# A change to a kernel

A Trainium2 kernel in Tile. Each change is traced through the code before it is run; then its result is given, and at the end why.

## The inputs

From the reference program:

~~~python
D_MODEL = 1024
BATCH = 1
SEQ = 256
DEPTH = 2
N_EVEN = (DEPTH + 1) // 2
N_ODD = DEPTH // 2
D_FF = 2816
NORM_EPS = 1e-6
ATTN_HEADS = 8
HEAD_DIM = 64
ATTN_WIDTH = ATTN_HEADS * HEAD_DIM
ROT_DIM = HEAD_DIM // 4
ROPE_THETA = 500000.0
MOBA_BLOCK = 256
MOBA_TOPK = 3
MOBA_Q_CHUNK = 32
LRU_WIDTH = 512
LRU_HEADS = 8
LRU_HEAD_DIM = LRU_WIDTH // LRU_HEADS
LRU_CONV = 4
LRU_C = 8.0
AB_IN = 3 * ATTN_WIDTH + 2 * LRU_WIDTH
AB_OUT = ATTN_WIDTH + LRU_WIDTH
SC_WIDTH = D_MODEL
SC_CONV = 3
D_MIX = D_MODEL
S5_WIDTH = D_MIX // 2
S5_GROUP_CH = 16
S5_GROUPS = S5_WIDTH // S5_GROUP_CH
S5_STATE = 64
S5_CHUNK = 128
GLA_WIDTH = D_MIX - S5_WIDTH
GLA_HEADS = 4
GLA_DK = GLA_WIDTH // 2
GLA_HEAD_K = GLA_DK // GLA_HEADS
GLA_HEAD_V = GLA_WIDTH // GLA_HEADS
GLA_GATE_RANK = 16
GLA_GATE_TAU = 16.0
GLA_CHUNK = 64
IN_SPLITS = (S5_WIDTH, S5_WIDTH + GLA_DK, S5_WIDTH + 2 * GLA_DK, S5_WIDTH + 2 * GLA_DK + GLA_WIDTH, S5_WIDTH + 2 * GLA_DK + 2 * GLA_WIDTH)
N_EXPERTS = 8
def setup_inputs(seed=0):
    out = dict(first_inputs(seed))
    for name, value in second_inputs(seed + 1).items():
        if name != "x":
            out[name + "_2"] = value
    return out
def setup_inputs(seed=0):
    import zlib
    import numpy as np
    out = dict(_drawn_inputs(seed))
    spreads = {}
    factors = {'lru_gate_a_b': 7.186,
     'lru_gate_x_b': 7.593,
     'mod_b_2': 3.749,
     's5_lam_re_2': 64.0,
     's5_lam_im_2': 29.344,
     's5_log_dt_2': 32.472,
     's5_b_re_2': 33.512,
     's5_b_im_2': 43.824,
     's5_c_re_2': 46.816,
     's5_c_im_2': 40.544,
     's5_b_glu_2': 51.32,
     'gla_b_alpha_2': 8.0,
     'gla_head_gain_2': 5.431,
     'moe_b_router_2': 4.804,
     'ln_ffn_b_2': 3.464}
    for name, (base, spread) in spreads.items():
        noise = np.random.default_rng([zlib.crc32(name.encode()), seed]).standard_normal(out[name].shape)
        drawn = base * np.exp(spread * noise) if base else spread * noise
        out[name] = jnp.asarray(drawn.astype(out[name].dtype))
    for name, factor in factors.items():
        out[name] = (out[name] * factor).astype(out[name].dtype)
    return out
~~~

## The kernel

This version passes the check below. Parts that the changes do not touch are left out, as marked.

~~~python
import math
from contextlib import ExitStack
import concourse.bass as bass
import concourse.tile as tile
from concourse import mybir
from concourse._compat import with_exitstack
from concourse.masks import make_identity
F32 = mybir.dt.float32
F32R = mybir.dt.float32r
I32 = mybir.dt.int32
BF16 = mybir.dt.bfloat16
AF = mybir.ActivationFunctionType
OP = mybir.AluOpType
AX = mybir.AxisListType
D = 1024
S = 256
KT = 8
DFF = 2816
# ... lines 19 to 23 left out
class Kern:
    def __init__(self, ctx, tc, I):
        self.tc, self.nc, self.I, self.ctx = tc, tc.nc, I, ctx
        p = lambda name, **kw: ctx.enter_context(tc.tile_pool(name=name, **kw))
        self.const = p("const", bufs=1)
        self.wp = p("weights", bufs=1)
        self.res = p("resid", bufs=1)
        self.act = p("act", bufs=1)
        self.small = p("small", bufs=4)
        self.prep = p("prep", bufs=1)
        self.dram = p("dram", bufs=1, space=bass.MemoryType.DRAM)
        self.ps = p("psum", bufs=1, space=bass.MemoryType.PSUM)
        nc = self.nc
        self.later = []
        self.ready, self.hold, self.hold_for = {}, (), 0
        self.C = {}
        self.x = [self.res.tile([128, D], F32, name="x%d" % t) for t in range(2)]
        self.C["pre"] = self.const.tile([128, 2, 3, 8], F32, name="pre")
        nc.sync.dma_start(self.x[0], I["x"][0:128, :])
        nc.sync.dma_start(self.C["pre"], I["pre"])
        gate = [I["f1g"][0, c] for c in range(2)]
        self.ahead(gate[:1], 4)
        nc.sync.dma_start(self.x[1], I["x"][128:256, :])
        self.ahead(gate[1:], 2)
        self.ident = self.const.tile([128, 128], F32, name="ident")
        make_identity(nc, self.ident)
# ... lines 50 to 60 left out
    def mm(self):
        return self.ps.tile([128, 512], F32, name="mm", tag="mm", bufs=3)
    def tr(self):
        return self.ps.tile([128, 512], F32, name="tr", tag="tr", bufs=1)
    def f4(self, name, dt=F32, shape=(128, 4, S)):
        return self.act.tile(list(shape), dt, name=name, tag="f4", bufs=12)
    def f2(self, name, shape=(128, 512), dt=F32):
        return self.act.tile(list(shape), dt, name=name, tag="f2", bufs=9)
    def weights(self, src, split=True, cols=2048, parts=1):
# ... lines 70 to 73 left out
        raw = self.wp.tile([128, 2048], F32, name="raw", tag="raw", bufs=4)[:, :cols]
        n = cols // parts
        cuts = [slice(n * i, n * i + n) for i in range(parts)]
# ... lines 77 to 80 left out
        hi = self.wp.tile([128, 2048], F32R, name="whi", tag="whi", bufs=4)[:, :cols]
        lo = self.wp.tile([128, 2048], F32R, name="wlo", tag="wlo", bufs=4)[:, :cols]
        with ExitStack() as st:
            if self.hold_for:
                self.hold_for -= 1
                for ins in self.hold:
                    st.enter_context(tc.issue_after(ins.ins))
            for c in cuts:
                nc.scalar.activation(hi[:, c], raw[:, c], AF.Copy)
                nc.vector.tensor_tensor(lo[:, c], raw[:, c], hi[:, c], op=OP.subtract)
        return hi, lo
    def ahead(self, srcs, parts=1):
        for src in srcs:
            self.ready[(src.tensor.name, src.offset)] = self.weights(src, parts=parts)
    def mm3(self, out, a, b, start, stop, **kw):
        mm = self.nc.tensor.matmul
        mm(out, lhsT=a[0], rhs=b[0], start=start, stop=False, **kw)
        mm(out, lhsT=a[0], rhs=b[1], start=False, stop=False, **kw)
        mm(out, lhsT=a[1], rhs=b[0], start=False, stop=stop, **kw)
    def rsqrt(self, v, n=1, factor=1.0):
        nc = self.nc
        y = self.small.tile([128, 8, n], F32, name="rsq", tag="rsq%d" % n)
        it = self.small.tile([128, n], I32, name="rsi", tag="rsi%d" % n)
        nc.vector.tensor_scalar(it, v.bitcast(I32), 1, None, op0=OP.logical_shift_right)
        nc.vector.tensor_scalar(y[:, 0].bitcast(I32), it, -1, 0x5F3759DF, op0=OP.mult, op1=OP.add)
# ... lines 106 to 116 left out
    def urgent(self):
        return self.tc.high_priority(offset=400)
    def mean_square(self, src):
        junk = self.act.tile([128, 1024], BF16, name="junk", tag="junk", bufs=1)
        ss = self.small.tile([128, 2], F32, name="ss", tag="ss")
        for h in range(2):
            s = slice(512 * h, 512 * h + 512)
            self.nc.scalar.activation(junk[:, s], src[:, s], AF.Square, scale=1.0 / 32, accum_out=ss[:, h:h + 1])
        return ss
    def rms_scale(self, src):
        ss = self.mean_square(src)
        v = self.small.tile([128, 1], F32, name="ssv", tag="ssv")
        self.nc.vector.tensor_scalar(v, ss[:, 0:1], ss[:, 1:2], RMS_EPS, op0=OP.add, op1=OP.add)
        return self.rsqrt(v)
    def row(self, src):
        g = self.f4("grow", shape=(128, 1024))
        self.nc.sync.dma_start(g, bass.AP(tensor=src.tensor, offset=src.offset, ap=[[0, 128], [1, 1024]]))
        return g
    def xt_tiles(self):
        return [[self.f4(n + str(h), F32R) for n in ("xth", "xtl")] for h in range(2)]
    def transposed(self, src, t, xt, gcols, bcols=None):
        nc = self.nc
        for half in range(2):
            p = self.tr()
            for i in range(4):
                k = 4 * half + i
                nc.tensor.transpose(p[:, 128 * i:128 * i + 128], src[:, 128 * k:128 * k + 128], self.ident)
            xg = self.f2("xg", (128, 4, 128))
            nc.vector.tensor_tensor(xg, p.rearrange("p (k s) -> p k s", k=4),
                                    gcols[:, 4 * half:4 * half + 4].unsqueeze(2).to_broadcast([128, 4, 128]),
                                    op=OP.mult)
            if bcols is not None:
                nc.vector.tensor_tensor(xg, xg, bcols[:, 4 * half:4 * half + 4].unsqueeze(2).to_broadcast([128, 4, 128]),
                                        op=OP.add)
            hi = xt[half][0][:, :, 128 * t:128 * t + 128]
            lo = xt[half][1][:, :, 128 * t:128 * t + 128]
            self.hold = (nc.scalar.activation(hi, xg, AF.Copy),
                         nc.vector.tensor_tensor(lo, xg, hi, op=OP.subtract))
        self.hold_for = 4
    def rows_times(self, xt, width, chunks, out, mid=None, apart=False):
        per = 2048 // width
        ps = [self.mm() for _ in range(2)]
        def one(t, c, w):
            for i in range(per):
                k = c * per + i
                cols = slice(i * width, (i + 1) * width)
                self.mm3(ps[t][:, :width], [x[:, k % 4, 128 * t:128 * t + 128] for x in xt[k // 4]],
                         (w[0][:, cols], w[1][:, cols]), k == 0, k == KT - 1)
        if apart:
            ws = [self.weights(ch) for ch in chunks]
            for t in range(2):
                for c, w in enumerate(ws):
                    one(t, c, w)
        else:
            for c, ch in enumerate(chunks):
# ... lines 172 to 174 left out
                if mid is not None and c == 0:
                    mid()
        with self.urgent():
            for t in range(2):
                out(t, ps[t][:, :width])
    def ffn(self, xt, scales, gate, up, down, dff, ahead=()):
        nc = self.nc
        accs = [self.acc() for _ in range(2)]
        blks = blocks_of(dff)
        span = lambda j: (KT * blks[j][0] // 2048, KT * blks[j][1] // 2048)
        def do_gate(j, mid=None):
            ci, n = span(j)
            sg = {}
            def put(t, p):
                sg[t] = self.f2("sg")[:, :blks[j][1]]
                nc.scalar.activation(sg[t], p, AF.Silu, scale=scales[t] if scales else 1.0)
            self.rows_times(xt, blks[j][1], [gate[ci + i] for i in range(n)], put, mid, apart=j == 0)
# ... lines 192 to 214 left out
        end = len(blks) - 1
# ... lines 216 to 229 left out
        lhs, src = todo[0]
# ... lines 231 to 235 left out
    def down(self, accs, units, first, last):
# ... lines 237 to 241 left out
        for t, h, u, i in order:
            lhs, w = units[u]
            cols = slice(1024 * i + 512 * h, 1024 * i + 512 * h + 512)
# ... lines 245 to 254 left out
    def out_proj(self, lhs, chunks, ahead=()):
        accs = [self.acc() for _ in range(2)]
        self.downs(accs, [(lhs[2 * c:2 * c + 2], ch) for c, ch in enumerate(chunks)], True, ahead)
        return accs
    def post_norm(self, accs, grow, factor, rows=None):
# ... lines 260 to 286 left out
    def cols_of(self, xt, chunks, out):
        ps = [self.mm() for _ in range(2)]
        for c, ch in enumerate(chunks):
            hi, lo = self.weights(ch)
            for b in range(4):
                o = ps[b // 2][:, 256 * (b % 2):256 * (b % 2) + 256]
                for i in range(4):
                    k = 4 * c + i
                    cols = slice(512 * i + 128 * b, 512 * i + 128 * b + 128)
# ... lines 296 to 300 left out
    def split_to(self, dst, src):
        return (self.nc.scalar.activation(dst[0], src, AF.Copy),
                self.nc.vector.tensor_tensor(dst[1], src, dst[0], op=OP.subtract))
# ... lines 304 to 321 left out
    def mixer_attn_lru(self, xt, scales, C, ahead=()):
        nc, I = self.nc, self.I
# ... lines 324 to 332 left out
        cols = C["lru"]
        gates = self.f4("gates", shape=(128, 2, 4, 128))
# ... lines 335 to 353 left out
        for w in range(2):
            for bb in range(2):
                p = self.mm()
                for b2 in range(2):
# ... lines 358 to 360 left out
                    nc.scalar.activation(ri[w][:, b], p[:, 256 * b2:256 * b2 + 256], AF.Tanh,
                                         bias=C["hbias"][:, 4 * w + b:4 * w + b + 1], scale=0.5)
# ... lines 363 to 406 left out
        accs = [self.acc() for _ in range(2)]
        for c in range(2):
            self.down(accs, [([[a[:, 2 * c + i] for a in rec] for i in range(2)], self.weights(I["abo"][2 + c]))], c == 0, False)
        with self.urgent():
            for hq in range(2):
                pt0 = [self.f2("pt0", (128, 2, S)) for _ in range(2)]
                pt1 = [self.f2("pt1", (128, 2, 128)) for _ in range(2)]
                for t in range(2):
                    w = 128 * (t + 1)
                    for s in range(2):
# ... lines 417 to 422 left out
                        sc = self.f2("sc", (128, 2, S))[:, :, :w]
# ... lines 424 to 426 left out
                        mx = self.small.tile([128, 2], F32, name="mx")
                        nc.vector.tensor_reduce(mx, sc, axis=AX.X, op=OP.max, negate=True)
                        sm = self.small.tile([128, 2], F32, name="sm")
# ... lines 430 to 457 left out
        self.hold_for = 2 + len(ahead)
# ... lines 459 to 472 left out
    def mixer_conv(self, xt, scales, C, ahead=()):
        nc, I = self.nc, self.I
# ... lines 475 to 477 left out
        for half in range(2):
# ... lines 479 to 500 left out
    def first_block(self, stages=None):
        nc, I, tc = self.nc, self.I, self.tc
        C = self.C
        C["rope"] = self.const.tile([128, 2, 32], F32, name="rope")
        nc.sync.dma_start(C["rope"], I["rope"])
        C["lru"] = self.const.tile([128, 32], F32, name="lru")
        nc.sync.dma_start(C["lru"], I["lru"])
        C["cconv"] = self.const.tile([128, 24], F32, name="cconv")
        nc.sync.dma_start(C["cconv"], I["cconv"])
        C["hbias"] = self.const.tile([128, 8], F32, name="hbias")
        nc.vector.tensor_scalar(C["hbias"], C["lru"][:, 20:28], 0.5, None, op0=OP.mult)
        C["causal"] = self.const.tile([128, 256], F32, name="causal")
        nc.vector.memset(C["causal"], 0.0)
        nc.gpsimd.affine_select(C["causal"][:, 128:256], C["causal"][:, 128:256], pattern=[[-1, 128]], base=0,
                                channel_multiplier=1, compare_op=OP.is_ge, fill=-1e30)
        for l in range(2):
            for part in range(3):
                if stages is not None and (l, part) not in stages:
                    continue
                grow = self.row(I["post"][l, part])
                after = {(0, 0): I["abi"][6:], (0, 1): I["f2g"][0], (0, 2): I["f1g"][1], (1, 0): I["cwi"][4:],
                         (1, 1): I["f2g"][1], (1, 2): I["win"][0]}[l, part]
                nxt = [after[c] for c in range(after.shape[0])][:2]
                xt = self.xt_tiles()
                with self.urgent():
                    for t in range(2):
                        self.transposed(self.x[t], t, xt, C["pre"][:, l, part])
                    scales = [self.rms_scale(self.x[t]) for t in range(2)]
                if part != 1:
                    n = 1 if part == 0 else 2
                    accs = self.ffn(xt, scales, I["f%dg" % n][l], I["f%du" % n][l], I["f%dd" % n][l], DFF,
                                    nxt)
                    self.post_norm(accs, grow, 0.5)
                elif l == 0:
                    self.post_norm(self.mixer_attn_lru(xt, scales, C, nxt), grow, 1.0)
                else:
                    self.post_norm(self.mixer_conv(xt, scales, C, nxt), grow, 1.0, scales)
    def modulation(self, l):
        nc, I, C = self.nc, self.I, self.C
        cols = self.modc[l]
        for v in range(6):
            acc = self.prep.tile([128, 1024], F32, name="macc", tag="p4", bufs=4)
# ... lines 543 to 552 left out
            if v in (2, 5):
                brow = self.prep.tile([128, 1024], F32, name="brow", tag="p4", bufs=4)[0:1]
                nc.sync.dma_start(brow, I["mod_b"][l, v:v + 1])
                for h in range(2):
                    p = self.mm()[0:1]
                    s_ = slice(512 * h, 512 * h + 512)
                    self.pin(nc.tensor.matmul(p, lhsT=C["ones"][:, 0:1], rhs=acc[:, s_], start=True, stop=True))
                    nc.vector.scalar_tensor_tensor(brow[:, s_], p, 1.0, brow[:, s_], op0=OP.add, op1=OP.add)
                nc.sync.dma_start(self.gates[l][v // 3:v // 3 + 1], brow)
            else:
                p = self.mm()
                for k in range(8):
                    self.pin(nc.tensor.matmul(p[:, k:k + 1], lhsT=acc[:, 128 * k:128 * k + 128], rhs=C["ones"][:, 0:1],
                                              start=True, stop=True))
# ... lines 567 to 573 stand in the diff
            for t in range(2):
                z = self.f4("z", shape=(128, 1024))
                st = self.small.tile([128, 2, 6], F32, name="bst")
                for h in range(2):
                    s = slice(512 * h, 512 * h + 512)
                    nc.vector.tensor_tensor(z[:, s], accs[t][:, s], gate[:, s], op=OP.mult)
# ... lines 580 to 598 stand in the diff
        nc.vector.tensor_scalar(k, k, 12582912.0, None, op0=OP.add)
        nc.vector.tensor_scalar(k, k, 12582912.0, None, op0=OP.subtract)
        nc.vector.scalar_tensor_tensor(dst, k, -6.28125, src, op0=OP.mult, op1=OP.add)
        nc.vector.scalar_tensor_tensor(dst, k, -1.9350051879882812e-3, dst, op0=OP.mult, op1=OP.add)
        nc.vector.scalar_tensor_tensor(dst, k, -3.0199159819567e-7, dst, op0=OP.mult, op1=OP.add)
        nc.vector.tensor_scalar(dst, dst, 3.1415925, -3.1415925, op0=OP.min, op1=OP.max)
    def sin_cos(self, sn, cs, ang):
        nc = self.nc
        nc.scalar.activation(sn, ang, AF.Sin)
        nc.scalar.activation(cs, ang, AF.Abs)
        nc.scalar.activation(cs, cs, AF.Sin, bias=self.halfpi, scale=-1.0)
    def s5_prepare(self, l):
        nc, I, C = self.nc, self.I, self.C
        sd = self.sd[l]
        pp = self.prep
        p4 = lambda name, shape=(128, 1024): pp.tile(list(shape), F32, name=name, tag="p4", bufs=4)
        pc = pp.tile([128, 3, 16], F32, name="s5p", bufs=1)
        nc.sync.dma_start(pc, I["s5p"][l])
        lre, lim = pc[:, 0], pc[:, 1]
        w = pp.tile([128, 19, 16], F32, name="s5w", bufs=1)
        tt = lambda o, a, b, op: nc.vector.tensor_tensor(o, a, b, op=op)
# ... lines 620 to 626 left out
        nc.scalar.activation(w[:, 6], w[:, 2], AF.Sin, scale=0.5)
        nc.scalar.activation(w[:, 7], w[:, 0], AF.Tanh, scale=0.5)
        ts(w[:, 8], w[:, 7], -1.0, OP.mult, 1.0, OP.add)
        nc.vector.reciprocal(w[:, 8], w[:, 8])
        nc.vector.scalar_tensor_tensor(w[:, 8], w[:, 7], 2.0, w[:, 8], op0=OP.mult, op1=OP.mult)
        ts(w[:, 9], w[:, 8], 1.0, OP.add)
        gp = pp.tile([128, 2, 16, 5], F32, name="s5g", bufs=1)
        fp = pp.tile([128, 2, 16, 4], F32, name="s5f", bufs=1)
# ... lines 635 to 646 left out
        nc.vector.reciprocal(w[:, 12], w[:, 12])
# ... lines 648 to 653 left out
        tt(w[:, 13], w[:, 13], w[:, 14], OP.subtract)
# ... lines 655 to 683 left out
        nc.scalar.activation(ang, ang, AF.Sin, bias=self.halfpi, scale=-1.0)
        nc.sync.dma_start(sd[11], ang)
        yield
        for blk in range(4):
# ... lines 688 to 707 left out
            T = p4("s5T", (128, 2, 4, 4, 32))
# ... lines 709 to 738 left out
            for s in range(4):
                rows = slice(32 * s, 32 * s + 32)
# ... lines 741 to 748 left out
    def s5_states(self, l, u2):
        nc = self.nc
        accs = [self.acc() for _ in range(2)]
# ... lines 752 to 801 left out
    def s5_gate(self, l, yg):
        nc, C = self.nc, self.C
# ... lines 804 to 808 left out
        for b in range(4):
            o = ps[b // 2][:, 256 * (b % 2):256 * (b % 2) + 256]
            for k in range(4):
                cols = slice(512 * k + 128 * b, 512 * k + 128 * b + 128)
# ... lines 813 to 822 left out
        nc, C = self.nc, self.C
        tt = lambda o, a, b, op: nc.vector.tensor_tensor(o, a, b, op=op)
# ... lines 825 to 827 left out
        nc.scalar.activation(T, T, AF.Tanh, scale=0.5)
# ... lines 829 to 848 left out
    def gla(self, l, qk, b64, b128, va, sg, mid):
        nc, C = self.nc, self.C
        tt = lambda o, a, b, op: nc.vector.tensor_tensor(o, a, b, op=op)
        q, k = qk[:, 0:2].rearrange("p a b -> p (a b)"), qk[:, 2:4].rearrange("p a b -> p (a b)")
        sm = self.f4("S", shape=(128, 2, 4, 128))
        Sm = [sm[:, s] for s in range(2)]
        X = self.f2("Sx", (128, 4, 128))
        for s in range(2):
            nc.gpsimd.memset(Sm[s], 0.0)
        def put(level, lhs, rhs):
            n = 1 << level
            for s in range(2):
                p = self.mm()
                rows = slice(64 * s, 64 * s + 64)
# ... lines 863 to 936 left out
    def mixer_s5_gla(self, l, xt, ahead=()):
        nc, I, C = self.nc, self.I, self.C
# ... lines 939 to 951 left out
        for k in range(KT):
            cols = slice(128 * k, 128 * k + 128)
            self.mm3(p[:, 0:256], (hi[:, cols], lo[:, cols]), [x[:, k % 4, :] for x in xt[k // 4]], k == 0, k == KT - 1)
        al = self.f2("al", (128, 256))
        nc.scalar.activation(al[0:16], p[0:16, 0:256], AF.Copy)
        zz = self.f2("zz", (128, 2, S))
        p = self.mm()
# ... lines 959 to 961 left out
        for b in range(2):
            nc.scalar.activation(zz[:, b], p[:, 256 * b:256 * b + 256], AF.Identity, bias=C["balpha"][:, l, b:b + 1])
        b64, b128 = self.gla_decays(zz)
        st = self.s5_states(l, u2)
        qk = self.f4("qk2")
        def put_qk(b, p):
            nc.scalar.activation(qk[:, b], p, AF.Copy, scale=0.125 if b < 2 else 1.0)
        self.cols_of(xt, [I["win"][l, 2], I["win"][l, 3]], put_qk)
        va = self.f4("va", shape=(128, 2, 512))
        def put_v(t, p):
            nc.scalar.activation(va[:, t], p, AF.Copy)
        self.rows_times(xt, 512, [I["win"][l, 4], I["win"][l, 5]], put_v)
        sg = self.f4("sg", shape=(128, 2, 512))
        hg = self.f2("hg")
        nc.sync.dma_start(hg, bass.AP(tensor=I["hgain"].tensor, offset=I["hgain"][l].offset, ap=[[0, 128], [1, 512]]))
        def put_g(t, p):
            th = self.f2("gth")
            nc.scalar.activation(th, p, AF.Tanh, scale=0.5)
            nc.vector.scalar_tensor_tensor(sg[:, t], th, 1.0, p, op0=OP.add, op1=OP.mult)
            nc.vector.scalar_tensor_tensor(sg[:, t], sg[:, t], 0.5, hg, op0=OP.mult, op1=OP.mult)
        self.rows_times(xt, 512, [I["win"][l, 6], I["win"][l, 7]], put_g)
# ... lines 983 to 988 left out
    def second_setup(self, layers=(0, 1)):
        nc, I, C = self.nc, self.I, self.C
        for name, shape in (("modb", [128, 2, 6, 8]), ("lncol", [128, 4, 2, 8]), ("bglu", [128, 2, 4]),
                            ("balpha", [128, 2, 2]), ("s5d", [128, 2, 16]), ("cvec", [128, 8])):
            C[name] = self.const.tile(shape, F32, name=name)
            nc.sync.dma_start(C[name], I[name])
        C["masks"] = self.const.tile([128, 8, 128], mybir.dt.uint8, name="masks")
        mf = self.f4("mf", shape=(128, 8, 128))
        nc.sync.dma_start(mf, I["masks"])
        nc.vector.tensor_copy(C["masks"], mf)
        C["cact"] = self.const.tile([128, 8], F32, name="cact")
        nc.scalar.activation(C["cact"], C["cvec"], AF.Silu)
        C["hglu"] = self.const.tile([128, 2, 4], F32, name="hglu")
        nc.vector.tensor_scalar(C["hglu"], C["bglu"], 0.5, None, op0=OP.mult)
        C["ones"] = self.const.tile([128, 128], F32, name="ones")
        nc.gpsimd.memset(C["ones"], 1.0)
        C["reset"] = self.const.tile([128, 256], F32, name="reset")
        nc.gpsimd.memset(C["reset"], 1.0)
        nc.gpsimd.memset(C["reset"].rearrange("p (a b) -> p a b", b=64)[:, :, 0:1], 0.0)
        C["count"] = self.const.tile([128, 64], F32, name="count")
        nc.gpsimd.iota(C["count"], pattern=[[1, 64]], base=1, channel_multiplier=0, allow_small_or_imprecise_dtypes=True)
        self.halfpi = self.const.tile([128, 1], F32, name="halfpi")
        nc.vector.memset(self.halfpi, math.pi / 2)
        self.modc = [self.res.tile([128, 6, 8], F32, name="modc%d" % l) for l in range(2)]
        self.sd = [self.dram.tile([13, 128, 1024], F32, name="s5d%d" % l) for l in range(2)]
        self.gates = [self.dram.tile([2, 1024], F32, name="gates%d" % l) for l in range(2)]
        self.prepared = {}
# ... lines 1016 to 1057 stand in the diff
        def begin(e):
            oh, oht = [], []
            for t in range(2):
                pe = posm[t][:, e:e + 1]
                if base:
                    pb = self.small.tile([128, 1], F32, name="pb")
                    nc.vector.tensor_scalar(pb, pe, float(-base), None, op0=OP.add)
                    pe = pb
                o = self.act.tile([128, 128], F32, name="oh", tag="oh", bufs=8)
                nc.vector.tensor_scalar(o, C["slots"], pe, None, op0=OP.is_equal)
                oh.append(o)
                p = self.tr()
                nc.tensor.transpose(p[:, 0:128], pe.to_broadcast([128, 128]), self.ident)
                o = self.act.tile([128, 128], F32R, name="oht", tag="oh", bufs=8)
                nc.vector.tensor_scalar(o, p[:, 0:128], C["slot"], None, op0=OP.is_equal)
                oht.append(o)
            xg = [self.f4(n, F32R, (128, 8, 128)) for n in ("xgh", "xgl")]
            for half in range(2):
                p = self.tr()
                for i in range(4):
                    k = 4 * half + i
                    o = p[:, 128 * i:128 * i + 128]
                    for t in range(2):
                        nc.tensor.matmul(o, lhsT=ns[t][:, 128 * k:128 * k + 128], rhs=oh[t], start=t == 0, stop=t == 1)
                full = self.f2("xgf", (128, 4, 128))
                for i in range(4):
# ... lines 1084 to 1090 stand in the diff
            for c in range(2):
                hi, lo = self.weights(I[w][e, 2 * j + c])
                for i in range(4):
                    k = 4 * c + i
                    cols = slice(512 * i, 512 * i + 512)
                    self.mm3(p, [x[:, k] for x in state[e][1]], (hi[:, cols], lo[:, cols]), k == 0, k == 7)
            return p
        def do_gate(e, j):
            sg = self.f2("esg")
            nc.scalar.activation(sg, product(e, j, "mg"), AF.Silu)
            return sg
        def do_up(e, j, sg):
            h = self.f2("eh")
            nc.vector.tensor_tensor(h, product(e, j, "mu"), sg, op=OP.mult)
            return h
        def turn(h):
            p = self.tr()
            for i in range(4):
                nc.tensor.transpose(p[:, 128 * i:128 * i + 128], h[:, 128 * i:128 * i + 128], self.ident)
            ht = [self.f2(n, (128, 4, 128), F32R) for n in ("eth", "etl")]
            self.split_to(ht, p.rearrange("p (a b) -> p a b", a=4))
            return ht
        def do_down(e, j, ht):
# ... lines 1114 to 1116 left out
            for c in range(2):
                hi, lo = self.weights(I["md"][e, 2 * j + c])
                for i in range(2):
                    k = 2 * c + i
                    for half in range(2):
                        cols = slice(1024 * i + 512 * half, 1024 * i + 512 * half + 512)
                        self.mm3(acc[:, 512 * half:512 * half + 512], [x[:, k] for x in ht],
                                 (hi[:, cols], lo[:, cols]), j == 0 and k == 0, j == nb - 1 and k == 3)
        def end(e):
            oht, _, acc = state.pop(e)
            ys = [self.f4(n, F32R, (128, 1024)) for n in ("ysh", "ysl")]
            self.split_to(ys, acc)
            for t in range(2):
                for half in range(2):
                    s = slice(512 * half, 512 * half + 512)
                    p = self.mm()
                    for w in range(2):
                        nc.tensor.matmul(p, lhsT=oht[t], rhs=ys[w][:, s], start=w == 0, stop=w == 1)
                    if e == 0 and base == 0:
                        nc.vector.tensor_scalar(fsum[t][:, s], p, comb[t][:, e:e + 1], None, op0=OP.mult)
                    else:
# ... lines 1138 to 1237 stand in the diff
    c = np.ascontiguousarray
    def kblocks(w):
        k, n = w.shape
        out = []
        for f0, fw in blocks_of(n):
            b = w[:, f0:f0 + fw].reshape(k // 128, 128, fw)
            per = 2048 // fw
            out.append(b.reshape(k // 128 // per, per, 128, fw).transpose(0, 2, 1, 3).reshape(-1, 128, 2048))
        return c(np.concatenate(out, 0))
    def rblocks(w):
        return c(w.reshape(-1, 2, 128, 1024).transpose(0, 2, 1, 3).reshape(-1, 128, 2048))
    A["x"] = c(inputs["x"].reshape(S, D))
# ... lines 1250 to 1259 left out
    col = lambda v: v.reshape(-1, 128).T
    cw = inputs["lru_conv_w"][0]
    A["lru"] = c(np.concatenate([
        cw.reshape(4, 4, 128).transpose(2, 1, 0).reshape(128, 16), col(inputs["lru_conv_b"][0]),
        col(inputs["lru_gate_a_b"][0].reshape(-1)), col(inputs["lru_gate_x_b"][0].reshape(-1)),
        col(inputs["lru_lambda"][0])], 1))
    A["cconv"] = c(inputs["c_conv_w"][0].reshape(3, 8, 128).transpose(2, 1, 0).reshape(128, 24))
    g = np.zeros((128, 2, 4, 128), np.float32)
    for w, name in enumerate(("lru_gate_a_w", "lru_gate_x_w")):
# ... lines 1269 to 1271 left out
    A["gates"] = g
    pos = np.arange(S, dtype=np.float32)
# ... lines 1274 to 1281 left out
    for n in ("ln_mix_g", "ln_mix_b", "ln_ffn_g", "ln_ffn_b"):
        A[n] = c(inputs[n + "_2"])
    A["lncol"] = c(np.stack([inputs[n + "_2"].reshape(2, 8, 128).transpose(2, 0, 1)
                             for n in ("ln_mix_g", "ln_mix_b", "ln_ffn_g", "ln_ffn_b")], 1))
# ... lines 1286 to 1301 left out
    for w, pre in enumerate(("s5_b", "s5_c")):
        for ri, post in enumerate(("_re_2", "_im_2")):
# ... lines 1304 to 1307 left out
            for g2 in range(2):
                bc[:, :, g2, :, w, ri, :, g2, :] = v[:, :, :, g2].transpose(0, 1, 3, 2, 4)
# ... lines 1310 to 1317 left out
    A["g2"] = kblocks(inputs["ffn_w_gate_2"][0])
    A["u2"] = kblocks(inputs["ffn_w_up_2"][0])
    A["d2"] = rblocks(inputs["ffn_w_down_2"][0])
    for n, name in (("mg", "moe_w_gate_2"), ("mu", "moe_w_up_2")):
        A[n] = np.stack([kblocks(w) for w in inputs[name][0]])
    A["md"] = np.stack([rblocks(w) for w in inputs["moe_w_down_2"][0]])
    A["wr"] = c(inputs["moe_w_router_2"][0].reshape(8, 128, 8).transpose(1, 0, 2))
    A["br"] = c(inputs["moe_b_router_2"][0])
    return A
@with_exitstack
def body(ctx, tc, I, out):
# ... lines 1329 to 1336 stand in the diff
    from concourse.bass_utils import run_bass_kernel_spmd as _run
    arrays = prep(inputs)
    nc = _bacc.Bacc("TRN2", target_bir_lowering=False, num_devices=1)
    I = {n: nc.dram_tensor("in_" + n, a.shape, mybir.dt.from_np(a.dtype), kind="ExternalInput").ap()
         for n, a in arrays.items()}
    out = nc.dram_tensor("out_0_dram", (S, D), F32, kind="ExternalOutput").ap()
    with tile.TileContext(nc) as tc:
        body(tc, I, out)
    r = _run(nc, [{"in_" + n: a for n, a in arrays.items()}], core_ids=[0])
    return r.results[0]["out_0_dram"].reshape(1, S, D)
~~~

## The check

Each version is built for the chip and then run in the instruction-level simulator with its race detector on. The run must end, and the outputs must be finite and agree with the reference within bounds. A version can fail by a data race, a semaphore race, a deadlock, NaN or inf, wrong values, a read of memory that it has not written, or a refusal by the build. The simulator fills memory that was never written with NaN and refuses most reads of bytes that still belong to an earlier tile. Tile gives a tile its slot at its first write; tiles of one tag take their slots in the order in which the code first writes them, while other ready work may be reordered; a deadlock over slots is found when the kernel is built. The race detector takes semaphore waits and drains, with what follows from them, as order. Queue order serves between TensorE's matmuls and transposes, except in the row-tile case below; on another engine it does not order a compute instruction's write after an earlier compute instruction's read, whatever the distance. It also counts as data races, when nothing orders them, two engines on one PSUM bank and 32-partition quadrant, reads included; two matmuls from different row tiles of one tiling mode into one bank and quadrant; and two Pool instructions in which different Q7 cores both read or both write the same 16 partitions, the cores being counted from each operand's start partition. A wait on an engine's compute instruction covers its earlier compute instructions. Most reads of SBUF or PSUM bytes last written under another tensor's name are refused, padding included.

## Change 1, to the kernel above

~~~diff
--- before.py
+++ after.py
@@ -567,7 +567,7 @@
                 nc.vector.scalar_tensor_tensor(cols[:, v], p[:, 0:8], 1.0 if v in (1, 4) else 0.0, C["modb"][:, l, v],
                                                op0=OP.add, op1=OP.add)
             yield
-    def layer_norm(self, accs, gate, grow, brow):
+    def layer_norm(self, accs, gate, router=None):
         nc = self.nc
         ns = []
         with self.urgent():
@@ -580,19 +580,33 @@
                     nc.vector.scalar_tensor_tensor(z[:, s], self.x[t][:, s], math.sqrt(2.0), z[:, s],
                                                    op0=OP.mult, op1=OP.add)
                     nc.vector.bn_stats(st[:, h], z[:, s])
+                if router is not None:
+                    lp = router.products(z)
                 mv = self.small.tile([128, 2], F32, name="bmv")
                 nc.vector.bn_aggr(mv, st)
                 v = self.small.tile([128, 1], F32, name="ssv", tag="ssv")
                 nc.vector.tensor_scalar(v, mv[:, 1:2], LN_EPS, None, op0=OP.add)
                 r = self.rsqrt(v)
+                if router is not None:
+                    router.select(t, lp, mv[:, 0:1], r)
                 for h in range(2):
                     s = slice(512 * h, 512 * h + 512)
                     nc.vector.tensor_scalar(z[:, s], z[:, s], mv[:, 0:1], r, op0=OP.subtract, op1=OP.mult)
                 ns.append(z)
+        return ns
+    def set_x(self, ns, grow, brow):
+        for h in range(2):
+            s = slice(512 * h, 512 * h + 512)
+            for t in range(2):
+                self.nc.vector.tensor_tensor(self.x[t][:, s], ns[t][:, s], grow[:, s], op=OP.mult)
+                self.nc.vector.tensor_tensor(self.x[t][:, s], self.x[t][:, s], brow[:, s], op=OP.add)
+    def store(self, ns, grow, brow, out):
         for t in range(2):
-            nc.gpsimd.tensor_tensor(self.x[t], ns[t], grow, op=OP.mult)
-            nc.gpsimd.tensor_tensor(self.x[t], self.x[t], brow, op=OP.add)
-        return ns
+            for h in range(2):
+                s = slice(512 * h, 512 * h + 512)
+                self.nc.vector.tensor_tensor(ns[t][:, s], ns[t][:, s], grow[:, s], op=OP.mult)
+                self.nc.vector.tensor_tensor(ns[t][:, s], ns[t][:, s], brow[:, s], op=OP.add)
+                self.nc.sync.dma_start(out[128 * t:128 * t + 128, s], ns[t][:, s])
     def reduce_angle(self, dst, src, k):
         nc = self.nc
         nc.vector.tensor_scalar(k, src, 1.0 / (2 * math.pi), None, op0=OP.mult)
@@ -1016,42 +1030,51 @@
         for l in layers:
             self.prepared[l] = [self.modulation(l), self.s5_prepare(l)]
             self.later += self.prepared[l]
-    def second_block(self, layers=(0, 1), stop=None):
+    def second_block(self, out, layers=(0, 1), stop=None):
         nc, I, C = self.nc, self.I, self.C
-        src = self.x
-        lncol = None
         while self.later:
             self.pump(1)
+        src, cols = self.x, {}
         for l in layers:
-            mc = self.modc[l]
             for part in range(2):
-                sc, shf = mc[:, 3 * part + 1], mc[:, 3 * part]
-                if lncol is not None:
-                    ab = self.small.tile([128, 2, 8], F32, name="ab")
-                    nc.vector.tensor_tensor(ab[:, 0], sc, lncol[0], op=OP.mult)
-                    nc.vector.tensor_tensor(ab[:, 1], sc, lncol[1], op=OP.mult)
+                sc, shf = self.modc[l][:, 3 * part + 1], self.modc[l][:, 3 * part]
+                if cols:
+                    i = 2 - 2 * part
+                    g, b = (C["lncol"][:, i + k, l if part else l - 1] for k in range(2))
+                    ab = self.res.tile([128, 2, 8], F32, name="ab%d%d" % (l, part))
+                    nc.vector.tensor_tensor(ab[:, 0], sc, g, op=OP.mult)
+                    nc.vector.tensor_tensor(ab[:, 1], sc, b, op=OP.mult)
                     nc.vector.tensor_tensor(ab[:, 1], ab[:, 1], shf, op=OP.add)
                     sc, shf = ab[:, 0], ab[:, 1]
+                cols[l, part] = sc, shf
+        router = Router(self, *cols[1, 1]) if 1 in layers else None
+        for l in layers:
+            for part in range(2):
                 name = "mix" if part == 0 else "ffn"
-                i = 2 * part
                 if part == 0 or l == 0:
                     xt = self.xt_tiles()
                     with self.urgent():
                         for t in range(2):
-                            self.transposed(src[t], t, xt, sc, shf)
+                            self.transposed(src[t], t, xt, *cols[l, part])
+                    if src is not self.x:
+                        self.set_x(src, *rows)
                     if part == 0:
-                        accs = self.mixer_s5_gla(l, xt, [I["g2"][c] for c in range(2)] if l == 0 else ())
+                        nxt = I["g2"] if l == 0 else I["mg"][0]
+                        accs = self.mixer_s5_gla(l, xt, [nxt[c] for c in range(2)])
                     else:
                         accs = self.ffn(xt, None, I["g2"], I["u2"], I["d2"], DFF2,
                                         [I["win"][1, c] for c in range(2)])
+                    gate = self.row(self.gates[l][part])
+                    rows = [self.row(I["ln_%s_%s" % (name, c)][l]) for c in "gb"]
                 else:
-                    accs = self.moe(src, sc, shf)
-                rows = [self.row(a) for a in (self.gates[l][part], I["ln_%s_g" % name][l], I["ln_%s_b" % name][l])]
-                src = self.layer_norm(accs, *rows)
-                lncol = C["lncol"][:, i, l], C["lncol"][:, i + 1, l]
+                    load = lambda: [self.row(a) for a in (self.gates[1][1], I["ln_ffn_g"][1], I["ln_ffn_b"][1])]
+                    accs, (gate, *rows) = self.moe(router, src, *cols[1, 1], lambda: self.set_x(src, *rows), load)
+                src = self.layer_norm(accs, gate, router if (l, part) == (1, 0) else None)
                 if stop == (l, part):
+                    self.set_x(src, *rows)
                     return
-    def experts(self, base, ns, sc, shf, posm, comb, fsum):
+        self.store(src, *rows, out)
+    def experts(self, base, ns, sc, shf, posm, comb, fsum, between=None, load=None):
         nc, I, C = self.nc, self.I, self.C
         nb = DFF2 // 512
         state = {}
@@ -1084,7 +1107,7 @@
                     k = 4 * half + i
                     nc.scalar.activation(full[:, i], p[:, 128 * i:128 * i + 128], AF.Identity,
                                          bias=shf[:, k:k + 1], scale=sc[:, k:k + 1])
-                self.split_to([a[:, 4 * half:4 * half + 4] for a in xg], full)
+                self.hold = self.split_to([a[:, 4 * half:4 * half + 4] for a in xg], full)
             state[e] = oht, xg
         def product(e, j, w):
             p = self.mm()
@@ -1138,100 +1161,136 @@
                         nc.vector.scalar_tensor_tensor(fsum[t][:, s], p, comb[t][:, e:e + 1], fsum[t][:, s],
                                                        op0=OP.mult, op1=OP.add)
         todo = [(e, j) for e in range(8) for j in range(nb)]
-        begin(0)
+        with self.urgent():
+            begin(0)
+        self.hold_for = 2 if self.hold else 0
         h = do_up(0, 0, do_gate(0, 0))
+        rows = ended = None
         for n, (e, j) in enumerate(todo):
             if j == 2 and e < 7:
                 begin(e + 1)
+            if (e, j) == (0, 3) and between is not None:
+                between()
+            if (e, j) == (7, 4) and load is not None:
+                rows = load()
             if n + 1 < len(todo):
                 sg = do_gate(*todo[n + 1])
                 ht = turn(h)
+                if ended is not None:
+                    end(ended)
+                    ended = None
                 h = do_up(*todo[n + 1], sg)
             else:
                 ht = turn(h)
             do_down(e, j, ht)
             if j == nb - 1:
-                end(e)
-    def moe(self, src, sc, shf):
+                ended = e
+        end(ended)
+        return rows
+    def moe(self, router, src, sc, shf, between, load):
         nc, I, tc, C = self.nc, self.I, self.tc, self.C
+        with self.urgent():
+            cnti = router.ranks()
+        fsum = [self.f4("fsum", shape=(128, 1024)) for _ in range(2)]
+        rows = self.experts(0, src, sc, shf, router.posm, router.comb, fsum, between, load)
+        most = nc.values_load(cnti[0:1, 0:1], min_val=0, max_val=S)
+        with tc.If(most > 128):
+            self.experts(128, src, sc, shf, router.posm, router.comb, fsum)
+        return fsum, rows
+class Router:
+    def __init__(self, k, sc, shf):
+        nc, I, C = k.nc, k.I, k.C
+        self.k = k
         tt = lambda o, a, b, op: nc.vector.tensor_tensor(o, a, b, op=op)
-        wr = self.const.tile([128, 8, 8], F32, name="wr")
+        wr = k.const.tile([128, 8, 8], F32, name="wr")
         nc.sync.dma_start(wr, I["wr"])
-        br = self.const.tile([128, 8], F32, name="br")
+        br = k.const.tile([128, 8], F32, name="br")
         nc.sync.dma_start(br, bass.AP(tensor=I["br"].tensor, offset=I["br"].offset, ap=[[0, 128], [1, 8]]))
-        upper = self.const.tile([128, 128], F32, name="upper")
-        nc.gpsimd.memset(upper, 1.0)
-        nc.gpsimd.affine_select(upper, upper, pattern=[[1, 128]], base=-1, channel_multiplier=-1,
+        self.upper = k.const.tile([128, 128], F32, name="upper")
+        nc.gpsimd.memset(self.upper, 1.0)
+        nc.gpsimd.affine_select(self.upper, self.upper, pattern=[[1, 128]], base=-1, channel_multiplier=-1,
                                 compare_op=OP.is_ge, fill=0.0)
-        before = self.const.tile([128, 8, 8], F32, name="before")
-        nc.gpsimd.memset(before, 1.0)
-        nc.gpsimd.affine_select(before, before, pattern=[[1, 8], [-1, 8]], base=-1, channel_multiplier=0,
+        self.before = k.const.tile([128, 8, 8], F32, name="before")
+        nc.gpsimd.memset(self.before, 1.0)
+        nc.gpsimd.affine_select(self.before, self.before, pattern=[[1, 8], [-1, 8]], base=-1, channel_multiplier=0,
                                 compare_op=OP.is_ge, fill=0.0)
-        C["slots"] = self.const.tile([128, 128], F32, name="slots")
+        C["slots"] = k.const.tile([128, 128], F32, name="slots")
         nc.gpsimd.iota(C["slots"], pattern=[[1, 128]], base=0, channel_multiplier=0, allow_small_or_imprecise_dtypes=True)
-        C["slot"] = self.const.tile([128, 1], F32, name="slot")
+        C["slot"] = k.const.tile([128, 1], F32, name="slot")
         nc.gpsimd.iota(C["slot"], pattern=[[0, 1]], base=0, channel_multiplier=1, allow_small_or_imprecise_dtypes=True)
-        keep = lambda name, n=8: [self.const.tile([128, n], F32, name=name + str(t)) for t in range(2)]
-        sel, comb, posm = keep("sel"), keep("comb"), keep("posm")
+        keep = lambda name, n=8: [k.const.tile([128, n], F32, name=name + str(t)) for t in range(2)]
+        self.sel, self.comb, self.posm = keep("sel"), keep("comb"), keep("posm")
+        self.w = k.const.tile([128, 8, 8], F32, name="wrs")
+        sw = k.const.tile([128, 8, 8], F32, name="wrh")
+        tt(self.w, wr, sc.unsqueeze(2).to_broadcast([128, 8, 8]), OP.mult)
+        tt(sw, wr, shf.unsqueeze(2).to_broadcast([128, 8, 8]), OP.mult)
+        self.sums = k.const.tile([128, 2, 8], F32, name="wsum")
+        for i, w in enumerate((self.w, sw)):
+            p = k.mm()
+            for c in range(8):
+                nc.tensor.matmul(p[:, 0:8], lhsT=C["ones"], rhs=w[:, c], start=c == 0, stop=c == 7)
+            if i == 0:
+                nc.vector.tensor_copy(self.sums[:, 0], p[:, 0:8])
+            else:
+                tt(self.sums[:, 1], p[:, 0:8], br, OP.add)
+    def products(self, z):
+        k, nc = self.k, self.k.nc
+        lp = k.mm()
+        for half in range(2):
+            p = k.tr()
+            for i in range(4):
+                c = 4 * half + i
+                nc.tensor.transpose(p[:, 128 * i:128 * i + 128], z[:, 128 * c:128 * c + 128], k.ident)
+            zt = k.f2("zt", (128, 4, 128))
+            nc.scalar.activation(zt, p.rearrange("p (a b) -> p a b", a=4), AF.Copy)
+            for i in range(4):
+                c = 4 * half + i
+                nc.tensor.matmul(lp[:, 0:8], lhsT=zt[:, i], rhs=self.w[:, c], start=c == 0, stop=c == 7)
+        return lp
+    def select(self, t, lp, mean, r):
+        k, nc = self.k, self.k.nc
+        tt = lambda o, a, b, op: nc.vector.tensor_tensor(o, a, b, op=op)
+        col = lambda name, n=1: k.small.tile([128, n], F32, name=name)
+        lg = col("lg", 8)
+        nc.vector.scalar_tensor_tensor(lg, self.sums[:, 0], mean, lp[:, 0:8], op0=OP.mult, op1=OP.subtract)
+        nc.vector.scalar_tensor_tensor(lg, lg, r, self.sums[:, 1], op0=OP.mult, op1=OP.subtract)
+        a = lg.unsqueeze(2).to_broadcast([128, 8, 8])
+        b = lg.unsqueeze(1).to_broadcast([128, 8, 8])
+        cmp = k.small.tile([128, 2, 8, 8], F32, name="cmp", bufs=1)
+        tt(cmp[:, 0], b, a, OP.is_lt)
+        tt(cmp[:, 1], b, a, OP.is_equal)
+        tt(cmp[:, 1], cmp[:, 1], self.before, OP.mult)
+        tt(cmp[:, 0], cmp[:, 0], cmp[:, 1], OP.add)
+        rk = col("rk", 8)
+        nc.vector.tensor_reduce(rk, cmp[:, 0], axis=AX.X, op=OP.add)
+        nc.vector.tensor_scalar(self.sel[t], rk, 2.0, None, op0=OP.is_lt)
+        mx = col("lmx")
+        nc.vector.tensor_reduce(mx, lg, axis=AX.X, op=OP.min)
+        ex = col("lex", 8)
+        nc.scalar.activation(ex, lg, AF.Exp, bias=mx, scale=-1.0)
+        tt(ex, ex, self.sel[t], OP.mult)
+        sm = col("lsm")
+        nc.vector.tensor_reduce(sm, ex, axis=AX.X, op=OP.add)
+        nc.vector.reciprocal(sm, sm)
+        nc.vector.tensor_scalar(self.comb[t], ex, sm, None, op0=OP.mult)
+    def ranks(self):
+        k, nc, C = self.k, self.k.nc, self.k.C
+        sel, posm = self.sel, self.posm
         for t in range(2):
-            lp = self.mm()
-            for half in range(2):
-                p = self.tr()
-                for i in range(4):
-                    k = 4 * half + i
-                    nc.tensor.transpose(p[:, 128 * i:128 * i + 128], src[t][:, 128 * k:128 * k + 128], self.ident)
-                xf = self.f2("xf", (128, 4, 128))
-                for i in range(4):
-                    k = 4 * half + i
-                    nc.scalar.activation(xf[:, i], p[:, 128 * i:128 * i + 128], AF.Identity,
-                                         bias=shf[:, k:k + 1], scale=sc[:, k:k + 1])
-                for i in range(4):
-                    k = 4 * half + i
-                    nc.tensor.matmul(lp[:, 0:8], lhsT=xf[:, i], rhs=wr[:, k], start=k == 0, stop=k == 7)
-            lg = self.small.tile([128, 8], F32, name="lg")
-            tt(lg, lp[:, 0:8], br, OP.add)
-            a = lg.unsqueeze(2).to_broadcast([128, 8, 8])
-            b = lg.unsqueeze(1).to_broadcast([128, 8, 8])
-            cmp = self.small.tile([128, 2, 8, 8], F32, name="cmp", bufs=1)
-            tt(cmp[:, 0], b, a, OP.is_gt)
-            tt(cmp[:, 1], b, a, OP.is_equal)
-            tt(cmp[:, 1], cmp[:, 1], before, OP.mult)
-            tt(cmp[:, 0], cmp[:, 0], cmp[:, 1], OP.add)
-            rk = self.small.tile([128, 8], F32, name="rk")
-            nc.vector.tensor_reduce(rk, cmp[:, 0], axis=AX.X, op=OP.add)
-            nc.vector.tensor_scalar(sel[t], rk, 2.0, None, op0=OP.is_lt)
-            mx = self.small.tile([128, 1], F32, name="lmx")
-            nc.vector.tensor_reduce(mx, lg, axis=AX.X, op=OP.max, negate=True)
-            ex = self.small.tile([128, 8], F32, name="lex")
-            nc.scalar.activation(ex, lg, AF.Exp, bias=mx)
-            tt(ex, ex, sel[t], OP.mult)
-            sm = self.small.tile([128, 1], F32, name="lsm")
-            nc.vector.tensor_reduce(sm, ex, axis=AX.X, op=OP.add)
-            nc.vector.reciprocal(sm, sm)
-            nc.vector.tensor_scalar(comb[t], ex, sm, None, op0=OP.mult)
-        for t in range(2):
-            p = self.mm()
+            p = k.mm()
             if t:
                 nc.tensor.matmul(p[:, 0:8], lhsT=C["ones"], rhs=sel[0], start=True, stop=False)
-            nc.tensor.matmul(p[:, 0:8], lhsT=upper, rhs=sel[t], start=t == 0, stop=True)
+            nc.tensor.matmul(p[:, 0:8], lhsT=self.upper, rhs=sel[t], start=t == 0, stop=True)
             nc.vector.scalar_tensor_tensor(posm[t], p[:, 0:8], 1.0, sel[t], op0=OP.add, op1=OP.mult)
             nc.vector.tensor_scalar(posm[t], posm[t], -1.0, None, op0=OP.add)
-        p = self.mm()
+        p = k.mm()
         for t in range(2):
             nc.tensor.matmul(p[:, 0:8], lhsT=C["ones"], rhs=sel[t], start=t == 0, stop=t == 1)
-        cnt = self.const.tile([128, 1], F32, name="cnt")
+        cnt = k.const.tile([128, 1], F32, name="cnt")
         nc.vector.tensor_reduce(cnt, p[:, 0:8], axis=AX.X, op=OP.max)
-        cnti = self.const.tile([128, 1], I32, name="cnti")
+        cnti = k.const.tile([128, 1], I32, name="cnti")
         nc.vector.tensor_copy(cnti, cnt)
-        fsum = [self.f4("fsum", shape=(128, 1024)) for _ in range(2)]
-        self.experts(0, src, sc, shf, posm, comb, fsum)
-        most = nc.values_load(cnti[0:1, 0:1], min_val=0, max_val=S)
-        with tc.If(most > 128):
-            self.experts(128, src, sc, shf, posm, comb, fsum)
-        return fsum
-    def store(self, out):
-        for t in range(2):
-            self.nc.sync.dma_start(out[128 * t:128 * t + 128, :], self.x[t])
+        return cnti
 def prep(inputs):
     import numpy as np
     A = {}
@@ -1329,8 +1388,7 @@
     k = Kern(ctx, tc, I)
     k.second_setup()
     k.first_block()
-    k.second_block()
-    k.store(out)
+    k.second_block(out)
 def kernel(**inputs):
     import numpy as np
     import concourse.bacc as _bacc
~~~

### Trace

1. Hunks in order.
- `layer_norm` drops `grow`, `brow`, gains `router.products(z)` and `router.select`; tags `mm`, `tr`, `f2`, `small`.
- New `set_x` and `store` on VectorE replace the GpSimd update of `self.x`; tag `f4`, `out`.
- `second_block`: `ab` tiles move to `res` up front; `set_x` is deferred; `mg[0]` chunks are prefetched through `nxt`.
- `experts`: `self.hold`, `hold_for = 2`, `between`, `load`, deferred `end`; tags `whi`/`wlo`, `oh`, `f4`, `acc`.
- `Router` holds constants, folded weights, negated logits, `ranks`.
- `body` calls `second_block(out)`.

2. `lncol` indices. Part 0 gives `i = 2`, layer `l - 1`: for (1,0) that is `ln_ffn_g/b` of layer 0. Part 1 gives `i = 0`, layer `l`: `ln_mix_g/b`. At (0,0) `cols` is empty, so raw `modc` is used. This matches the old carried `lncol`; `modc` is complete after the `pump` loop.

3. Router algebra. Logit = r·(z·W' − mean·ΣW') + Σ(shf·wr) + br, with W' = `wr`·`sc`. The all-ones `lhsT` sums over partitions and eight chunks into every partition, so `sums[:, 0]` = ΣW' and `sums[:, 1]` = Σshf·wr + br. First op: `sums0*mean - lp`; second: that·r − `sums1` = −logit. `is_lt` on negated values equals the old `is_gt`. `min` gives −max logit; `Exp(-lg + mx)` = exp(logit − max). The formula is equivalent, and all operands are fp32.

4. In-place `z`. `products` transposes `z` on TensorE before `tensor_scalar(z[:, s], z[:, s], ...)` overwrites it; Tile tracks this write-after-read on the tile. `lp` is the only PSUM tensor input of its op. It takes one of three `mm` slots and is freed by the first `select` op. `tr` (bufs=1) cycles per half: the copy to `zt` frees it, and accumulation into `lp` stays in another bank.

5. `set_x` timing. `self.x` is read in each `layer_norm`. (0,1) and (1,0) call `set_x(src, *rows)` before `rows` is reassigned, with the previous norm's pair. For (1,1), `between()` runs at (0,3) while `rows` still holds the mix pair; the tuple assignment follows `moe`'s return. `set_x` only reads `ns`, so `begin` still gathers normalised values. `store` scales `ns` and writes four 128×512 blocks of `out`: rows 0–255, columns 0–1023 are covered.

6. `f4` slots (12) at (0,1) and (1,0): live are `ns` 2, `rows` 2, `xt` 4 = 8. `set_x` needs no new tile and frees 4. The printed mixer tiles `qk`, `va`, `sg`, `sm` come later. The other mixer allocations are left out.

7. Prefetch of `mg[0]`. `product(0, 0, "mg")` calls `weights(I["mg"][0, c])`; offset and name equal those of `nxt[c]`, the key `ahead` uses. The lookup in `weights` is left out. The two chunks hold 2 of 4 `whi`/`wlo` slots through `layer_norm`, which loads no weights. `do_up(0, 0)` takes the other two, and `hold_for = 2` issues them after `begin(0)`'s split. That split waits on `ranks` and `tr`, neither on a weight slot, so no cycle forms.

8. Deferred `end`, pass with `base == 0`. `nb = DFF2 // 512`; `DFF2` is left out. With 2816, `nb` = 5 and j = 4 exists. At (e, nb−1): `do_down` closes the group, `ended = e`. At (e+1, 0): gate(e+1, 1), `turn`, `end(e)`, `do_up`, then `do_down(e+1, 0)`. So `end(e)` reads `acc` before the next expert's first down write in trace order; the `acc` allocation itself is left out. The last trip (7, nb−1) takes the else branch and `end(7)` follows the loop. `mm` tiles in `end` are each freed by their VectorE op.

9. `oh` tag (8). `begin(e+1)` at (e, 2) adds 4; `oht(e)` holds 2; `oht(e−1)` was freed at (e, 0). Peak 6.

10. `f4` in the first expert pass. (0,0): `ns` 2, mix rows 2, `xg(0)` 2 = 6; `fsum` gets slots at first write. (0,2): `xg(1)` → 8. (0,3): rows freed; `xg(0)` is last read by up(0, nb−1). (1,0): `ys` 2, `fsum` 2, `ns` 2, `xg(1)` 2 = 8. (7,4): `ns` is read again inside the `If`, so it stays: `ns` 2, `fsum` 2, `xg(7)` 2, rows 3 = 9; `end(7)` adds `ys`, at most 11.

11. `f4` inside `tc.If(most > 128)`. Held across it: `ns` 2, `fsum` 2, and the three new rows, read after the block. That is 7, leaving 5; before the change 8 were free. `begin(0)`: `xg(0)` 2. (0,2): `xg(1)` → 4. `xg(0)` is freed after up(0, nb−1), traced at (0, nb−2). (1,0): `ys` 2 plus `xg(1)` = 4. (1,2): does `xg(2)` wait on `ys`? `ys` is freed by the scatter matmuls of `end(0)`, traced earlier, whose inputs already have slots. Peak in trace order is 4, within 5, on every expert.

12. `hold` in the `If`. The line after `begin(0)` sets `hold_for = 2`, and `self.hold` names the split inside this block. The first two `weights` calls, gate(0,0), consume it; `self.ready` entries for `mg[0]`: if the lookup did not pop, the `If` would reread the prefetched tiles, still valid `mg[0]` data but pinning 2 slots. The lookup is left out. With fresh loads, the weight split is queued behind the `xg` split, which depends on no weight.

13. Engine neighbours. The `affine_select` after `memset` pairs are unchanged Pool ops on full partition ranges, ordered by tile dependency. New VectorE ops in `set_x`, `store` and `select` all start at partition 0, so no two-quadrant input arises. The `mm` tile in `__init__` is read by VectorE only after `stop` at c = 7. Removed Pool updates carried dependencies on `x`, now held by VectorE writes.

14. New names. `ab01`, `ab10`, `ab11`, `wrs`, `wrh`, `wsum`, `zt` are fully written before being read. `sel`, `comb` are written in `select` for t = 0, 1 at (1,0), before `ranks`. SBUF growth is about 0.5 KiB per partition; the total cannot be formed from the printed lines. `zt` has `xf`'s shape in `f2`.

15. Numerics. `sums0*mean - lp` cancels mildly, since z is of unit order with small mean; a top-2 flip needs a near tie at fp32 rounding level.

16. Weighing. No fault follows from the printed lines. The riskiest new access is the three `load()` rows held across the `If`, cutting free `f4` slots to 5; `end(ended)` ahead of the next `begin` at `j == 2` keeps the need at 4. Remaining risks, in order: a slot deadlock from unprinted allocations, SBUF space, a routing flip. The forecast is a pass.

Verdict before the run: it passes the check (chance of passing: 70 in 100).

### Result

The version deadlocked.

~~~text
DeadlockException: Deadlock detected!
Tile xgh_19968 (needed by I-19951, BassTileConditionalBlock from kernel.py::1197) is waiting for a slot of tag 'f4' of pool 'act' (bufs=12); only 7 of that tag's slots are held (by fsum_12509, fsum_12510, grow_19620, grow_19622, grow_19624, z_12357, z_12425), but this control-flow block can't start until as many are free as its body uses.
If the tiles on a line above must be live at the same time, raise bufs= for their tag or give some of them another tag.
  line 1401, in kernel: with tile.TileContext(nc) as tc:
~~~

## Trying a fix

The message says that the block opened by `tc.If(most > 128)` cannot start: it waits to give `xgh` a slot of `f4` while 7 of 12 are held, by two `fsum`, three `grow` and two `z`. All are read after or inside the block. The three `grow` come from `load()` at `(7, 4)`, added by the change; earlier the rows were read after the block, leaving 8 slots. Step 11 counts 5 free and a peak of 4 in trace order. But the block wants enough slots for its body free at once. `ys` of expert 0, `xg(1)` and `xg(2)` together already make 6 of the tiles that the body uses, more than the 5 free slots. One repair is to keep the rows out of `f4`. Tag `p4` of `prep` has four slots of that size, and its printed users finish in the `pump` loop, so the early load can stay.

~~~diff
--- before.py
+++ after.py
@@ -129,6 +129,9 @@
         self.nc.vector.tensor_scalar(v, ss[:, 0:1], ss[:, 1:2], RMS_EPS, op0=OP.add, op1=OP.add)
         return self.rsqrt(v)
-    def row(self, src):
-        g = self.f4("grow", shape=(128, 1024))
+    def row(self, src, late=False):
+        if late:
+            g = self.prep.tile([128, 1024], F32, name="lrow", tag="p4", bufs=4)
+        else:
+            g = self.f4("grow", shape=(128, 1024))
         self.nc.sync.dma_start(g, bass.AP(tensor=src.tensor, offset=src.offset, ap=[[0, 128], [1, 1024]]))
         return g
@@ -1068,5 +1071,5 @@
                     rows = [self.row(I["ln_%s_%s" % (name, c)][l]) for c in "gb"]
                 else:
-                    load = lambda: [self.row(a) for a in (self.gates[1][1], I["ln_ffn_g"][1], I["ln_ffn_b"][1])]
+                    load = lambda: [self.row(a, True) for a in (self.gates[1][1], I["ln_ffn_g"][1], I["ln_ffn_b"][1])]
                     accs, (gate, *rows) = self.moe(router, src, *cols[1, 1], lambda: self.set_x(src, *rows), load)
                 src = self.layer_norm(accs, gate, router if (l, part) == (1, 0) else None)
~~~

Across the `If` only two `z` and two `fsum` hold `f4`, so 8 slots are free, as in the version that passed. The rows take 3 of the 4 `p4` slots, at the size those already have, so SBUF does not grow. No printed line uses `p4` after the preparation. The risks left are an unprinted `p4` user, a larger need of the reordered body, and a fault hidden by the deadlock; they weigh less than the restored margin. Chance of passing: 86 in 100.

The patched version passed the check.

The deadlock shows that 5 free `f4` slots are too few for the block, and the pass shows that 8 are enough. Neither shows the body's exact need. The patched version was not run on a chip. The patch cures the fault for the check and keeps the early `load()`. It gives up three of the four `p4` slots until the end, and a left-out user of that tag was not ruled out by reading.

## Why change 1 failed

The deciding rule comes from the message: a conditional block cannot start until enough slots are free for the tiles that its body uses, and no tile held across it gives one back meanwhile. The number that must be free is not printed; the two versions place it above 5 and at most 8. No value that `begin(e + 2)` reads comes from `end(e)`, so no data dependency makes it wait for `ys` to be freed.

The original kernel has the same `If`, but it loaded `rows` only after `moe` returned. That order left 8 of the tag's 12 slots free when the block started.

On a chip. The build stops while the instructions are being ordered, so no program exists and nothing reaches a chip.

The trace in hindsight. Step 11 counted the seven held tiles and the 5 free slots correctly, then closed with "Peak in trace order is 4, within 5, on every expert." It assumed that a conditional block can start with as few free slots as its peak in trace order, and take and return them one tile at a time, as straight-line code does. It asked whether `xg(2)` waits on `ys`, but did not count `xg(1)`, `ys` and `xg(2)` together as tiles that the body uses. The only count known to pass was 8 free, and the change removed 3 of them.

Step 16 named this place as the riskiest but repeated that the need stays "at 4". It put the deadlock risk on unprinted allocations, when every tile that the message names is allocated in printed lines.

Step 8's `nb` = 5 borrowed 2816 from `DFF`. `DFF2` is not printed, and the finding does not depend on it.

To carry over. When a change makes more tiles stay live across a `tc.If`, compare the tag's free slots at entry with the count that was free in the version that passed, not with the peak in trace order.
